# A change to a kernel

A Trainium2 kernel in raw Bass. Each change is traced through the code before it is run; then its result is given, and at the end why.

## The inputs

From the reference program:

~~~python
D_MODEL = 1024
BATCH = 1
SEQ = 256
DEPTH = 2
N_MIXERS = 2
POOL_WINDOWS = (2, 4, 8, 16)
N_POOL_GROUPS = len(POOL_WINDOWS)
POOL_GROUP_DIM = D_MODEL // N_POOL_GROUPS
HEAD_DIM = 64
N_HEADS = D_MODEL // HEAD_DIM
DIL_CONFIGS = ((128, 1), (512, 4), (2048, 16))
N_DIL_GROUPS = len(DIL_CONFIGS)
ATTN_WIDTH = N_HEADS * HEAD_DIM
QKV_WIDTH = N_DIL_GROUPS * 3 * ATTN_WIDTH
D_FF = 2816
MACARON_WEIGHT = 0.5
ALPHA = (2.0 * DEPTH) ** 0.25
BETA = (8.0 * DEPTH) ** -0.25
LN_EPS = 1e-5
MASK_VALUE = -1e30
CTX_LEN = 256
GRID_W = 64
EPS = 1e-6
N_MOD = 9
FNET_GROUPS = 4
FNET_GROUP_DIM = 128
FNET_DIM = FNET_GROUPS * FNET_GROUP_DIM
NA_HEADS = 8
NA_HEAD_DIM = 64
NA_DIM = NA_HEADS * NA_HEAD_DIM
NA_KH = 8
NA_KW = 16
AB_IN_DIM = FNET_DIM + 3 * NA_DIM
AB_OUT_DIM = FNET_DIM + NA_DIM
MLA_HEADS = 8
MLA_NOPE = 128
MLA_ROPE = 64
MLA_V = 128
MLA_Q_RANK = 384
MLA_KV_RANK = 128
MLA_IN_DIM = MLA_Q_RANK + MLA_KV_RANK + MLA_ROPE
ROPE_BASE = 10000.0
Q_BLOCK = 128
def setup_inputs(seed=0):
    out = dict(first_inputs(seed))
    for name, value in second_inputs(seed + 1).items():
        if name != "x":
            out[name + "_2"] = value
    return out
def setup_inputs(seed=0):
    import zlib
    import numpy as np
    out = dict(_drawn_inputs(seed))
    spreads = {}
    factors = {'norm_g_2': 8.0,
     'ab_rpb_2': 8.0,
     'mla_g_q_2': 8.0,
     'mla_g_kv_2': 24.094,
     'final_g_2': 7.884}
    for name, (base, spread) in spreads.items():
        noise = np.random.default_rng([zlib.crc32(name.encode()), seed]).standard_normal(out[name].shape)
        drawn = base * np.exp(spread * noise) if base else spread * noise
        out[name] = jnp.asarray(drawn.astype(out[name].dtype))
    for name, factor in factors.items():
        out[name] = (out[name] * factor).astype(out[name].dtype)
    return out
~~~

## The kernel

This version passes the check below. Parts that the changes do not touch are left out, as marked.

~~~python
from contextlib import ExitStack
import numpy as np
import concourse.bass as bass
from concourse import mybir
F32 = mybir.dt.float32
F32R = mybir.dt.float32r
ALU = mybir.AluOpType
ACT = mybir.ActivationFunctionType
AX_X = mybir.AxisListType.X
P = 128
S = 256
D = 1024
# ... lines 13 to 33 left out
RAW_SLOTS = 4
# ... lines 35 to 38 left out
class Dry:
    def op(self, *args, **kwargs):
        return self
    activation = tensor_tensor = tensor_scalar = scalar_tensor_tensor = tensor_copy = op
    tensor_reduce = reciprocal = memset = matmul = transpose = dma_start = then_inc = op
    preload_act_table_set = wait_ge = op
class Line:
    def __init__(self, e):
        self.e, self.seen = e, {}
    def wait_ge(self, sem, n):
        if sem is not None and self.seen.get(sem.name, 0) < n:
            self.seen[sem.name] = n
            self.e.wait_ge(sem, n)
class Marks:
    def __init__(self):
        self.value, self.count, self.sem, self.wet = {}, {}, {}, False
    def begin(self, make):
        self.sem = {name: make(name) for name in self.count}
        self.count = dict.fromkeys(self.count, 0)
        self.wet = True
    def mark(self, name, *events, by=1):
        self.count[name] = self.count.get(name, 0) + by
        for event in events:
            self.value[event] = (name, self.count[name])
        return self.sem.get(name), by
    def at(self, *event):
        if not self.wet:
            return None, 0
        name, n = self.value[event]
        return self.sem[name], n
class Attention:
    def __init__(self, k, tag, items, begin, keys, bufs, groups):
        self.tag, self.items, self.begin, self.keys, self.groups = tag, items, begin, keys, groups
        self.weights, self.turned, self.k = bufs[0:4], bufs[4:8], k
        self.slots = max(begin) + 4
    def due(self, slot, after):
        return [i for i, s in enumerate(self.begin) if s + after == slot]
# ... lines 76 to 84 stand in the diff
        self.marks = Marks()
        self.plan = []
        self.points = {}
        self.use = {}
        self.col = {}
        self.row_plan = [
            [(0, "ln_gain", 48), (48, "ln_bias", 48)],
            [(0, "norm_g_2", 48), (48, "pool_scale", 8), (56, "final_g_2", 8), (64, "mla_g_q_2", 3),
             (67, "mla_g_kv_2", 1), (68, "c_2", 8), (76, "c_ctx_2", 8)],
            [(0, "ada_b_2.0", 72)],
            [(0, "ada_b_2.1", 72)],
        ]
        for g, parts in enumerate(self.row_plan):
            for r0, name, n in parts:
                self.col[name] = g * P + r0
        self.row_sizes = [parts[-1][0] + parts[-1][2] for parts in self.row_plan]
        w = {}
        for i in range(DEPTH):
            w[2 * i] = [a[f"ffn1_w_{k}"][i] for k in ("gate", "up", "down")]
            w[2 * i + 1] = [a[f"ffn2_w_{k}"][i] for k in ("gate", "up", "down")]
            w[4 + 2 * i] = [a[f"ffn_w_{k}_2"][i, 0] for k in ("gate", "up", "down")]
            w[5 + 2 * i] = [a[f"ffn_w_{k}_2"][i, 1] for k in ("gate", "up", "down")]
        self.ffn_w = w
        self.ffn_n = [S, S, S, S, 2 * S, 2 * S, 2 * S, S]
    def gain(self, name, i):
        c = self.col[name] + i
        return self.m["cols"][:, c:c + 1]
    def ps(self, *key):
# ... lines 113 to 122 left out
    def attention_buffers(self):
        buf = self.m["tmp"][:, 2048:4096].rearrange("p (i n) -> p i n", i=4)
        return buf, [buf[:, 0, :], buf[:, 1, :], self.m["exp"][:, :]]
# ... lines 126 to 130 left out
    def dilated_attention(self):
        items = [(hq, c, t) for hq in range(4) for c in range(2) for t in range(2)]
        begin = [9 * hq + (2 * c + t) * (2 if hq < 3 else 1) for hq, c, t in items]
        return Attention(self, "dil", items, begin, [512] * 16, [self.m["tmp"][:, i * 512:(i + 1) * 512] for i in range(8)],
                         [(hq * 2 + c, t, 2) for hq, c, t in items])
# ... lines 136 to 160 left out
class Pe:
    def __init__(self, k, e):
        self.k, self.m, self.q, self.mark, self.at = k, k.m, Line(e), k.marks.mark, k.marks.at
        self.taken = self.ticks = 0
        self.ring, self.user = list(range(8)), {}
        self.period = 5
        self.halves = [(layer, n, half) for layer in range(DEPTH) for n in range(N_MOD * D // 512)
                       for half in range(2)]
        self.norming = None
    def bank(self, *key, alone=None):
# ... lines 171 to 174 left out
        if not self.k.marks.wet:
# ... lines 176 to 180 left out
    def take(self, src, parts=None):
# ... lines 182 to 184 left out
        if not self.k.marks.wet:
# ... lines 186 to 189 left out
    def point(self, name, ahead):
        if not self.k.marks.wet:
            self.k.points.setdefault(len(self.k.plan) + ahead, []).append(name)
    def mm(self, out, lhs, rhs, start=True, stop=True, *events):
        done = self.q.e.matmul(out, lhs, rhs, start=start, stop=stop)
        if events:
            done.then_inc(*self.mark("product", *events))
    def mm3(self, out, w, x, start, stop, *events):
        self.mm(out, w[0], x[0], start, False)
        self.mm(out, w[0], x[1], False, False)
        self.mm(out, w[1], x[0], False, stop, *events)
    def transpose(self, out, in_, *events):
        n = in_.shape[0]
        done = self.q.e.transpose(out, in_, self.m["ident"][0:n, 0:n])
        if events:
            done.then_inc(*self.mark("product", *events))
    def accumulate(self, hi, lo, out, n_k, x, events, order=None, midway=None):
        for i, c in enumerate(order or range(n_k)):
# ... lines 208 to 210 left out
            for j, o in enumerate(out):
# ... lines 212 to 221 left out
    def project(self, tag, w_dram, n_out, x, n, backwards=False, order=None, epoch=None):
        view = w_dram.rearrange("(k p) n -> p k n", p=P)
        width = min(2 * P, n_out)
        for c0 in sorted(range(0, n_out, width), reverse=backwards):
            unit, hi, lo = self.take(view[:, :, c0:c0 + width])
            keys = [(*tag, c0 // P + i) for i in range((width + P - 1) // P)]
            if self.norming and n == 2 * S:
                self.start_product(unit, hi, lo, epoch, keys)
            else:
                self.product(unit, hi, lo, hi.shape[1], x, n, keys, order)
    def product(self, unit, hi, lo, n_k, x, n, keys, order=None):
        banks = [self.bank(*key) for key in keys]
        events = [[("full", key)] for key in keys]
# ... lines 235 to 237 left out
    def start_product(self, unit, hi, lo, epoch, keys):
        banks = [self.bank(*key) for key in keys]
        self.accumulate(hi, lo, [b[:, 0:S] for b in banks], DC, self.inputs(epoch, 0, S), [(), ()],
                        midway=self.advance)
        events = [[("full", keys[0])], [("full", keys[1]), ("used", unit)]]
# ... lines 243 to 249 left out
    def mean(self, name, s, total):
        ps = self.bank("mean", name, s)
        self.q.wait_ge(*self.at("ones"))
        self.q.wait_ge(*self.at("total", name, s))
        self.mm(ps[:, 0:S], self.m["mean_w"][:, :], total, True, True, ("full", ("mean", name, s)))
    def tick(self):
# ... lines 256 to 259 left out
        if not self.k.marks.wet:
# ... lines 261 to 263 left out
        if half:
# ... lines 265 to 268 left out
            for j in range(4):
                for c in range(2):
                    self.mm(ps[:, 2 * j + c:2 * j + c + 1], acc[:, c, j * P:(j + 1) * P],
                            self.m["ones"][:, 0:1], True, True,
                            *([("full", ("ada", layer, n))] if j == 3 and c == 1 else ()))
    def setup(self):
        self.q.wait_ge(*self.at("ident"))
# ... lines 276 to 283 left out
    def columns(self):
        self.q.wait_ge(*self.at("rows"))
        ps = self.bank("cols")
        for g, n in enumerate(self.k.row_sizes):
            self.transpose(ps[:, g * P:g * P + n], self.m["stat"][0:n, 3, g * P:(g + 1) * P],
                           *([("full", ("cols",))] if g == 3 else ()))
    def ffn(self, i, epoch, out_norm, both_norm=None):
# ... lines 291 to 296 left out
        for g, (first, last) in enumerate(self.k.groups(n)):
            for f0 in range(first, last, 2):
# ... lines 299 to 306 left out
                for name in names:
                    w = gate if name == "gate" else up
                    keys = [(name, i, f0), (name, i, f0 + 1)]
                    unit, hi, lo = self.take(w[:, :, f0 * P:f0 * P + 2 * P])
                    if self.norming:
                        self.start_product(unit, hi, lo, epoch, keys)
                    else:
                        self.product(unit, hi, lo, DC, x, n, keys)
# ... lines 315 to 319 left out
            for d0 in range(0, DC - 2 if streams else DC, 2):
                keys = [("down", i, g, d0), ("down", i, g, d0 + 1)]
                banks = [self.bank(*key) for key in keys]
                for f0, f1 in parts:
# ... lines 324 to 326 left out
                    for d in range(2):
                        events = ([("full", keys[d])] if f1 == last else []) + ([("used", unit)] if d else [])
# ... lines 329 to 342 left out
    def down_by_stream(self, i, g, first, last, down, both_norm):
# ... lines 344 to 346 left out
        for s in BOTH:
            keys = [("down", i, g, DC - 2, s), ("down", i, g, DC - 1, s)]
            banks = [self.bank(*key) for key in keys]
            for (f0, f1), (unit, hi, lo) in zip(parts, units):
                for d in range(2):
                    events = ([("full", keys[d])] if f1 == last else []) + \
# ... lines 353 to 376 left out
    def variance(self, name):
        square = self.k.tmp_chunks()[:, :, S:2 * S]
        ps = self.bank("var", name)
        for d in range(DC):
            self.q.wait_ge(*self.at("square", name, d // 2))
            self.mm(ps[:, 0:S], self.m["mean_w"][:, :], square[:, d, :], d == 0, d == DC - 1,
# ... lines 383 to 401 left out
    def attend(self, tag, items, scores, parts, width, values):
        buf, exps = self.k.attention_buffers()
        for step in range(len(items) + 3):
            if step < len(items):
                scores(items[step], self.bank("scores", tag, step), ("full", ("scores", tag, step)))
            i = step - 2
            if 0 <= i < len(items):
                ps = self.bank("turned", tag, i)
                self.q.wait_ge(*self.at("exp", tag, i))
                n_p = parts(items[i])
                for c in range(n_p):
                    self.transpose(ps[:, c * P:(c + 1) * P], exps[i % 3][:, c * P:(c + 1) * P],
                                   *([("full", ("turned", tag, i))] if c == n_p - 1 else ()))
            i = step - 3
            if i >= 0:
                turned = buf[:, 2 + i % 2, :]
                ps = self.bank("values", tag, i)
                self.q.wait_ge(*self.at("free", ("turned", tag, i)))
                n_p = parts(items[i])
                for c, v in enumerate(values(items[i])):
                    self.mm(ps[:, 0:width], turned[:, c * P:(c + 1) * P], v, c == 0, c == n_p - 1,
                            *([("full", ("values", tag, i))] if c == n_p - 1 else ()))
    def attend_slot(self, att, slot, scores, values):
        tag = att.tag
        for i in att.due(slot, 0):
            banks = [self.bank("scores", tag, i, j) for j in range(2)]
            scores(att.items[i], banks, [("full", ("scores", tag, i, j)) for j in range(2)])
        for i in att.due(slot, 2):
# ... lines 430 to 440 stand in the diff
                self.bank("attended", tag, group, alone=7)
            self.q.wait_ge(*self.at("free", ("turned", tag, i, 0)))
            self.q.wait_ge(*self.at("free", ("turned", tag, i, 1)))
            events = [("values", tag, i)] + ([("full", ("attended", tag, group))] if place == places - 1 else [])
            values(att.items[i], i, self.k.ps("attended", tag, group), place, events)
    def turn_rows(self, tag, n_tiles, n_chunks, last_item):
        rows = self.m["tmp"][:, 0:2048].rearrange("p (t n) -> p t n", t=n_tiles)
        self.q.wait_ge(*self.at("free", ("values", *last_item)))
        for c in range(n_chunks):
            ps = self.bank("rows", tag, c)
            for t in range(n_tiles):
                self.transpose(ps[:, t * P:(t + 1) * P], rows[:, t, c * P:(c + 1) * P],
                               *([("full", ("rows", tag, c))] if t == n_tiles - 1 else ()))
    def value_rows(self, tag, w_dram, x, n_tiles):
        n_k, n = w_dram.shape[0] // P, w_dram.shape[1]
        view = w_dram.rearrange("(k p) n -> p k n", p=P)
        width = min(UNIT // n_k, 512, n)
        for c0 in range(0, n, width):
            unit, hi, lo = self.take(view[:, :, c0:c0 + width])
            for t in range(n_tiles):
                ps = self.bank("v", *tag, c0, t)
                tok = slice(t * P, (t + 1) * P)
                for c in range(n_k):
                    xh, xl = x(c)
                    self.mm(ps[:, 0:width], xh[:, tok], hi[:, c, :], c == 0, False)
                    self.mm(ps[:, 0:width], xh[:, tok], lo[:, c, :], False, False)
                    events = [("full", ("v", *tag, c0, t))] + ([("used", unit)] if t == n_tiles - 1 else [])
                    self.mm(ps[:, 0:width], xl[:, tok], hi[:, c, :], False, c == n_k - 1,
                            *(events if c == n_k - 1 else ()))
    def dilated_mixer(self, epoch):
# ... lines 471 to 474 left out
        att = self.k.dilated_attention()
        def scores(item, banks, events):
# ... lines 477 to 479 left out
            for g, k0, n, col in ((0, 0, S, 0), (1, t * P, P, S), (2, t * P, P, S + P)):
                for j in range(2):
                    r = slice(j * HEAD, (j + 1) * HEAD)
                    self.mm(banks[j][:, col:col + n], qT[r, g, c, t * P:(t + 1) * P], kT[r, g, c, k0:k0 + n],
                            True, True, *([events[j]] if g == 2 else ()))
        def values(item, i, out, place, events):
            hq, c, t = item
            v = self.k.dilated_buffers(hq)[2]
            for n, (tile, g) in enumerate(((0, 0), (1, 0), (t, 1), (t, 2))):
                for j in range(2):
                    e = (2 * c + j) * HEAD
                    self.mm(out[j * HEAD:(j + 1) * HEAD, place * P:(place + 1) * P], v[:, tile, g, e:e + HEAD],
                            att.turned[(2 * i + j) % 4][:, n * P:(n + 1) * P], n == 0, n == 3,
                            *(events if n == 3 and j == 1 else ()))
        self.ring.remove(7)
        slot = -9
        for hq in range(HEADS // 4):
            for g in range(DIL_GROUPS):
                for which in range(3):
# ... lines 499 to 503 left out
                    self.attend_slot(att, slot, scores, values)
                    slot += 1
        for slot in range(slot, att.slots):
            self.attend_slot(att, slot, scores, values)
# ... lines 508 to 510 left out
    def fourier_na_mixer(self, epoch):
# ... lines 512 to 521 left out
        for g in range(4):
            for t in range(4):
                ps = self.bank("spec", g, t)
                self.mm(ps[:, 0:256], uT[:, g, t * P:(t + 1) * P], dft_d, True, True,
# ... lines 526 to 534 left out
        for g in range(4):
            ps = self.bank("four", g)
            for s in BOTH:
                for i, (c, f) in enumerate(((0, 0), (1, 0), (0, 1), (1, 1))):
                    self.mm(ps[:, s * S:(s + 1) * S], spec[:, 2 * s + c, g, f * P:(f + 1) * P],
# ... lines 540 to 543 left out
        def scores(item, ps, event):
# ... lines 545 to 547 left out
            self.mm(ps[:, 0:n_keys], qT[r:r + HEAD, c, t * P:(t + 1) * P], kT[r:r + HEAD, c, k0:k0 + n_keys],
# ... lines 549 to 556 left out
    def project_gated(self, epoch, w_dram, norm):
# ... lines 558 to 564 left out
        for s in BOTH:
            keys = [("na_out", DC - 2, s), ("na_out", DC - 1, s)]
            banks = [self.bank(*key) for key in keys]
            events = [[("full", keys[0])], [("full", keys[1])] + ([("used", unit)] if s else [])]
# ... lines 569 to 571 left out
    def latent_sum(self, name, first, n_chunks, n):
        ps = self.bank("sum", name)
        self.q.wait_ge(*self.at("latent_square", name))
        for i in range(n_chunks):
            self.mm(ps[:, 0:n], self.m["mean_w"][:, :], self.m["work"][:, first + i * n:first + (i + 1) * n],
                    i == 0, i == n_chunks - 1, *([("full", ("sum", name))] if i == n_chunks - 1 else ()))
    def mla_mixer(self, epoch):
# ... lines 579 to 590 left out
        ps = self.bank("kr")
        self.mm(ps[:, 0:n], b["dup"], b["kr"][0:ROPE, :], True, True, ("full", ("kr",)))
        ps = self.bank("kr_turned")
        self.mm(ps[:, 0:S], b["dup_rotate"], b["kr"][0:ROPE, 0:S], True, True, ("full", ("kr_turned",)))
# ... lines 595 to 597 left out
        for j in range(MLA_HEADS // 2):
# ... lines 599 to 611 left out
            self.mm(ps[:, 0:S], b["rotate"], b["spare"][:, 0:S], True, True, ("full", ("rotated", j)))
# ... lines 613 to 623 left out
        def scores(item, ps, event):
            t, h = item
            r = (h % 2) * ROPE
            self.mm(ps[:, 0:n], b["qn"][:, h, t * P:(t + 1) * P], b["kn"][:, h, :], True, False)
            self.mm(ps[:, 0:n], b["qr"][r:r + ROPE, h // 2, t * P:(t + 1) * P], b["kr"][r:r + ROPE, :],
# ... lines 629 to 643 left out
    def program(self):
        self.setup()
        self.ffn(0, "x0", "ln0")
        self.variance("ln0")
        self.pool_mixer("ln0")
        self.variance("ln1")
        self.ffn(1, "ln1", "ln2")
        self.variance("ln2")
        self.ffn(2, "ln2", "ln3")
        self.variance("ln3")
        self.dilated_mixer("ln3")
        self.variance("ln4")
        self.ffn(3, "ln4", "ln5")
        self.period = 2
        self.ffn(4, "r40", None, "rA")
        self.fourier_na_mixer("rA")
        self.ffn(5, "rB", None, "rC")
        self.ffn(6, "rC", None, "rD")
        self.mla_mixer("rD")
        self.ffn(7, "rE", "rF")
        self.finish()
class Act:
    def __init__(self, k, e):
        self.k, self.m, self.q, self.mark, self.at = k, k.m, Line(e), k.marks.mark, k.marks.at
        self.taken = self.split = self.place = 0
        self.norming = None
        self.tmp_free, self.stat_free, self.h_free, self.in_free = [], [], [], []
        self.chunk_free = {}
        self.x = {}
# ... lines 673 to 742 left out
    def columns(self):
        ps, cols = self.k.ps("cols"), self.m["cols"]
        self.q.wait_ge(*self.at("full", ("cols",)))
        for g, n in enumerate(self.k.row_sizes):
# ... lines 747 to 753 left out
    def ffn(self, i, out_norm, streams=(0,), both=None):
# ... lines 755 to 757 left out
        for g, (first, last) in enumerate(self.k.groups(n)):
# ... lines 759 to 900 left out
    def attend(self, tag, items, keys, biased, scale):
        m = self.m
        buf, exps = self.k.attention_buffers()
        for step in range(len(items) + 3):
            if step < len(items):
                n = keys(items[step])
                p = exps[step % 3][:, 0:n]
                src = p if biased(items[step]) else self.k.ps("scores", tag, step)[:, 0:n]
                neg, total = (m["soft"][:, i, step % 4:step % 4 + 1] for i in (1, 2))
                self.q.wait_ge(*self.at("neg_peak", tag, step))
                self.free([("full", ("turned", tag, step - 3))] if step > 2 else self.tmp_free)
                events = [("exp", tag, step)] + ([] if biased(items[step]) else [("free", ("scores", tag, step))])
                self.q.e.activation(p, src, ACT.Exp, bias=neg, scale=scale, accum_out=total).then_inc(
                    *self.mark("exp", *events))
            i = step - 2
            if 0 <= i < len(items):
                n = keys(items[i])
                self.q.wait_ge(*self.at("full", ("turned", tag, i)))
                self.free([("full", ("values", tag, i - 2))] if i > 1 else self.tmp_free)
                self.q.e.activation(buf[:, 2 + i % 2, 0:n], self.k.ps("turned", tag, i)[:, 0:n], ACT.Copy).then_inc(
                    *self.mark("weights", ("free", ("turned", tag, i))))
    def attend_slot(self, att, slot, biased, scale, attended):
        tag = att.tag
        for i in att.due(slot, 1):
            n = att.keys[i]
            for j in range(2):
                self.q.wait_ge(*self.at("neg_peak", tag, i, j))
                self.free([("full", ("turned", tag, i - 2, j))] if i > 1 else self.tmp_free)
                self.q.e.activation(att.weights[(2 * i + j) % 4][:, 0:n], self.k.ps("scores", tag, i, j)[:, 0:n],
                                    ACT.Exp, bias=att.soft(i, j, 1), scale=scale,
                                    accum_out=att.soft(i, j, 2)).then_inc(
                    *self.mark("exp", ("exp", tag, i, j), ("free", ("scores", tag, i, j))))
        for i in att.due(slot, 2):
            n = att.keys[i]
            for j in range(2):
                self.q.wait_ge(*self.at("full", ("turned", tag, i, j)))
                self.free([("values", tag, i - 2)] if i > 1 else self.tmp_free)
                self.q.e.activation(att.turned[(2 * i + j) % 4][:, 0:n], self.k.ps("turned", tag, i, j)[:, 0:n],
                                    ACT.Copy).then_inc(*self.mark("weights", ("free", ("turned", tag, i, j))))
        for i in att.due(slot, 3):
# ... lines 941 to 962 left out
    def dilated_mixer(self):
        quad = 4 * HEAD
        entry_free = self.h_free
        att = self.k.dilated_attention()
# ... lines 967 to 970 left out
        slot = -9
        for hq in range(HEADS // 4):
            qT, kT, v = self.k.dilated_buffers(hq)
            for g in range(DIL_GROUPS):
                self.h_free = entry_free if hq < 2 else [("full", ("scores", "dil", 4 * hq - 5, 1))]
                for which, dst, factor in ((0, qT, HEAD ** -0.5), (1, kT, 1.0)):
# ... lines 977 to 982 left out
                    self.attend_slot(att, slot, True, 1.0, attended)
                    slot += 1
                self.h_free = entry_free if hq < 2 else [("values", "dil", 4 * hq - 5)]
                self.value_rows(("dil", hq, g), D, quad, 2, lambda t, g=g: v[:, t, g, :])
                self.attend_slot(att, slot, True, 1.0, attended)
                slot += 1
        for slot in range(slot, att.slots):
            self.attend_slot(att, slot, True, 1.0, attended)
# ... lines 991 to 1131 left out
    def program(self):
        self.setup()
        self.ffn(0, "ln0")
        self.layer_norm("ln0", 0)
        self.pool_mixer()
        self.layer_norm("ln1", 1)
        self.ffn(1, "ln2")
        self.layer_norm("ln2", 2)
        self.ffn(2, "ln3")
        self.layer_norm("ln3", 3, permuted=True)
        self.dilated_mixer()
        self.layer_norm("ln4", 4)
        self.ffn(3, "ln5")
        self.ffn(4, "rA", BOTH, ("rA", 0, 1, 3))
        self.fourier_na_mixer()
        self.ffn(5, "rC", BOTH, ("rC", 1, 0, 0))
        self.ffn(6, "rD", BOTH, ("rD", 1, 1, 3))
        self.mla_mixer()
        self.rms_mod("rE", 1, 6)
        self.ffn(7, "rF")
        self.finish()
class Dve:
    def __init__(self, k, e):
        self.k, self.m, self.q, self.mark, self.at = k, k.m, Line(e), k.marks.mark, k.marks.at
        self.taken = self.split = self.place = self.ticks = 0
        self.period = 5
        self.halves = [(layer, n, half) for layer in range(DEPTH) for n in range(N_MOD * D // 512)
                       for half in range(2)]
        self.norming = None
        self.tmp_free, self.stat_free, self.h_free, self.in_free = [], [], [], []
        self.x = {}
# ... lines 1163 to 1182 left out
    def ada_products(self, layer, n, half):
# ... lines 1184 to 1189 left out
        for c_k in range(4):
            for c in range(2):
# ... lines 1192 to 1195 left out
                if half == c_k == 0:
                    self.q.e.tensor_scalar(o, w, factor, None, ALU.mult).then_inc(*self.mark("ada_added", *events))
                else:
                    self.q.wait_ge(*self.at("ada_part", layer, n, *((half, c_k - 1) if c_k else (0, 3)), c))
                    self.q.e.scalar_tensor_tensor(o, w, factor, o, ALU.mult, ALU.add).then_inc(
# ... lines 1201 to 1212 left out
            self.q.e.tensor_tensor(self.m["mod"][:, layer, 4 * n:4 * n + 4, :],
                                   ps[:, 0:8].rearrange("p (j c) -> p j c", c=2), bias, ALU.add).then_inc(
                *self.mark("mod", ("free", ("ada", layer, n)), ("mod", layer, n)))
# ... lines 1216 to 1232 left out
    def rms_gain(self, name, layer, i, scale):
# ... lines 1234 to 1237 left out
        self.q.e.scalar_tensor_tensor(self.m["gain"][:, :, :], self.m["mod"][:, layer, scale * DC:scale * DC + DC, :],
                                      1.0, norm_g, ALU.add, ALU.mult).then_inc(*self.mark("gain", ("gain", name)))
    def variance(self, name, s, key, factor, eps, t0, n=S):
# ... lines 1241 to 1243 left out
        self.q.e.tensor_scalar(v, self.k.ps(*key)[:, 0:n], factor, eps, ALU.mult, ALU.add).then_inc(
            *self.mark("variance", ("variance", name, s), ("free", key)))
    def newton(self, name, s, t0, n=S):
        v, y, t = (self.m["stat"][:, i, t0:t0 + n] for i in range(3))
        self.q.wait_ge(*self.at("rough_root", name, s))
        self.q.e.scalar_tensor_tensor(t, v, -0.5, y, ALU.mult, ALU.mult).then_inc(
            *self.mark("newton", ("newton", name, s, 0)))
        self.q.wait_ge(*self.at("newton", name, s, 0))
        self.q.e.tensor_tensor(t, t, y, ALU.mult).then_inc(*self.mark("newton", ("newton", name, s, 1)))
        self.q.wait_ge(*self.at("newton", name, s, 1))
        self.q.e.scalar_tensor_tensor(y, t, 1.5, y, ALU.add, ALU.mult).then_inc(
            *self.mark("newton", ("root", name, s)))
    def rms_chunks(self, name, norm, layer, shift, s, chunks):
# ... lines 1257 to 1259 left out
        for i, d in enumerate(chunks):
# ... lines 1261 to 1264 left out
            self.q.e.scalar_tensor_tensor(tmp[:, d, tok], self.m["x"][:, d, tok], g, y, ALU.mult, ALU.mult).then_inc(
# ... lines 1266 to 1301 left out
    def add_scaled(self, event, key, d, src, norm):
        x = self.m["x"][:, d, 0:S]
        self.q.wait_ge(*self.at(*self.x[0, d]))
        self.q.e.scalar_tensor_tensor(x, x, ALPHA, src, ALU.mult, ALU.add).then_inc(
# ... lines 1306 to 1308 left out
    def add_gated(self, layer, slot, event, key, d, streams, norm):
        ps = self.k.ps(*key)
        self.q.wait_ge(*self.at("full", key))
        self.q.wait_ge(*self.at("mod", layer, 2 * slot + 1))
        for s in streams:
            x = self.m["x"][:, d, s * S:s * S + S]
            gate = self.m["mod"][:, layer, slot * DC + d, s:s + 1]
# ... lines 1316 to 1318 left out
            self.q.e.scalar_tensor_tensor(x, p, gate, x, ALU.mult, ALU.add).then_inc(*self.mark("x_added", *events))
# ... lines 1320 to 1343 left out
    def ffn(self, i, out_norm, streams=(0,), gated=None, both=None):
# ... lines 1345 to 1347 left out
        for g, (first, last) in enumerate(self.k.groups(n)):
            for f0 in range(first, last, 2):
# ... lines 1350 to 1364 left out
                for f in (f0, f0 + 1):
# ... lines 1366 to 1369 left out
                    self.q.e.scalar_tensor_tensor(h32, s, 0.5, self.k.ps("up", i, f)[:, 0:n], ALU.mult,
                                                  ALU.mult).then_inc(*self.mark("h32", ("free", ("up", i, f))))
# ... lines 1372 to 1428 left out
    def layer_norm(self, name, index, permuted=False, split=True, meanwhile=None, feed=None):
# ... lines 1430 to 1444 left out
        for d in range(DC):
# ... lines 1446 to 1448 left out
            self.q.e.tensor_tensor(c, c, y, ALU.mult).then_inc(*self.mark("normed", ("normed", name, d)))
            if d % 2 == 0:
                self.q.wait_ge(*self.at("normed", name, d))
                self.q.e.tensor_scalar(x[:, d, :], c, gain, bias, ALU.mult, ALU.add).then_inc(
# ... lines 1453 to 1482 left out
    def pool_mixer(self):
# ... lines 1484 to 1487 left out
        inverse = self.m["const"][:, 0:4 * S].rearrange("p (g t) -> p g t", g=4)
# ... lines 1489 to 1491 left out
        def window(d):
# ... lines 1493 to 1508 left out
            inv = inverse[:, g, :][:, None, :].broadcast_to([P, 2, S])
# ... lines 1510 to 1512 left out
            self.q.e.tensor_tensor(stat, src[:, :, first:first + S], inv, ALU.mult).then_inc(
# ... lines 1514 to 1538 left out
    def attend(self, tag, items, keys, bias, scale, width, out):
        m = self.m
        _, exps = self.k.attention_buffers()
        for step in range(len(items) + 3):
            if step < len(items):
                item, n = items[step], keys(items[step])
                p, ps = exps[step % 3][:, 0:n], self.k.ps("scores", tag, step)
                peak, neg = (m["soft"][:, i, step % 4:step % 4 + 1] for i in range(2))
                self.q.wait_ge(*self.at("full", ("scores", tag, step)))
                src = ps[:, 0:n]
                if bias(item, None, None, None):
                    self.free([("full", ("turned", tag, step - 3))] if step > 2 else self.tmp_free)
                    bias(item, p, ps, ("free", ("scores", tag, step)))
                    self.q.wait_ge(*self.at("free", ("scores", tag, step)))
                    src = p
                self.q.e.tensor_reduce(peak, src, AX_X, ALU.max).then_inc(*self.mark("peak", ("peak", tag, step)))
                self.q.wait_ge(*self.at("peak", tag, step))
                self.q.e.tensor_scalar(neg, peak, -scale, None, ALU.mult).then_inc(
                    *self.mark("neg_peak", ("neg_peak", tag, step)))
            i = step - 3
            if i >= 0:
                key = ("values", tag, i)
                total, inv = (m["soft"][:, c, i % 4:i % 4 + 1] for c in (2, 3))
                self.q.wait_ge(*self.at("exp", tag, i))
                self.q.e.reciprocal(inv, total).then_inc(*self.mark("inverse", ("inverse", tag, i)))
                self.q.wait_ge(*self.at("full", key))
                self.q.wait_ge(*self.at("inverse", tag, i))
                self.free(self.tmp_free)
                self.q.e.tensor_scalar(out(items[i]), self.k.ps(*key)[:, 0:width], inv, None, ALU.mult).then_inc(
                    *self.mark("attended", ("free", key)))
    def attend_slot(self, att, slot, bias, scale, attended):
        tag = att.tag
        for i in att.due(slot, 0):
            n = att.keys[i]
            for j in range(2):
                ps = self.k.ps("scores", tag, i, j)
                self.q.wait_ge(*self.at("full", ("scores", tag, i, j)))
                if bias:
                    bias(att.items[i], j, ps, ("biased", tag, i, j))
                    self.q.wait_ge(*self.at("biased", tag, i, j))
                self.q.e.tensor_reduce(att.soft(i, j, 0), ps[:, 0:n], AX_X, ALU.max).then_inc(
                    *self.mark("peak", ("peak", tag, i, j)))
# ... lines 1581 to 1596 stand in the diff
                attended(group)
    def turn_rows(self, tag, n_tiles, n_chunks, chunk0, name, streams):
        n = n_tiles * P
        for c in range(n_chunks):
            hi, lo = (self.m[w][:, chunk0 + c, 0:n] for w in ("in_hi", "in_lo"))
            self.q.wait_ge(*self.at("in_hi", name, chunk0 + c, 0))
            self.free(self.in_free)
            self.q.e.tensor_tensor(lo, self.k.ps("rows", tag, c)[:, 0:n], hi.bitcast(F32), ALU.subtract).then_inc(
                *self.mark("in_lo", ("free", ("rows", tag, c)), *(("in", name, chunk0 + c, s) for s in streams)))
        self.tmp_free = [("full", ("rows", tag, n_chunks - 1))]
    def value_rows(self, k_rows, n):
        for _ in range(0, n, min(UNIT // (k_rows // P), 512, n)):
            self.take()
    def dilated_mixer(self):
        quad = 4 * HEAD
        dist = self.m["const"][:, 4 * S:].rearrange("p (t n) -> p t n", t=2)
        att = self.k.dilated_attention()
        tok = slice(S, 2 * S)
        self.q.wait_ge(*self.at("block1"))
        def bias(item, j, ps, event):
            hq, c, t = item
            slope = 2.0 ** (-8.0 * (4 * hq + 2 * c + j + 1) / 48)
            self.q.e.scalar_tensor_tensor(ps[:, :], dist[:, t, :], -float(slope), ps[:, :], ALU.mult,
                                          ALU.add).then_inc(*self.mark("biased", event))
        def attended(chunk):
            hi, lo = (self.m[w][:, chunk, tok] for w in ("in_hi", "in_lo"))
            self.q.wait_ge(*self.at("in_hi", "dil_rows", chunk, 1))
            self.q.e.tensor_tensor(lo, self.k.ps("attended", "dil", chunk)[:, 0:S], hi.bitcast(F32),
                                   ALU.subtract).then_inc(
                *self.mark("in_lo", ("free", ("attended", "dil", chunk)), ("in", "dil_rows", chunk, 1)))
        slot = -9
        for hq in range(HEADS // 4):
            for _ in range(3 * DIL_GROUPS):
                self.take()
                self.attend_slot(att, slot, bias, 1.0, attended)
                slot += 1
        for slot in range(slot, att.slots):
            self.attend_slot(att, slot, bias, 1.0, attended)
# ... lines 1635 to 1699 left out
    def latent_norm(self, name, tag, width, n, chunks, his, los):
# ... lines 1701 to 1703 left out
        for c, chunk in enumerate(chunks):
            self.q.wait_ge(*self.at("root", name, 0))
            self.q.wait_ge(*self.at("full", ("sum", tag)))
            self.q.e.scalar_tensor_tensor(chunk, chunk, self.k.gain(f"mla_g_{tag}_2", c), y, ALU.mult,
                                          ALU.mult).then_inc(*self.mark("latent", ("latent", tag, c)))
# ... lines 1709 to 1712 left out
    def mla_mixer(self):
# ... lines 1714 to 1728 left out
        self.q.e.tensor_tensor(spare[:, 0:S], self.k.ps("kr_turned")[:, 0:S], b["sin"], ALU.mult).then_inc(
            *self.mark("rope_part", ("free", ("kr_turned",))))
        self.q.e.tensor_copy(kr[:, S:n], self.k.ps("kr")[:, S:n]).then_inc(*self.mark("rope_part"))
        self.q.e.tensor_tensor(kr[:, 0:S], self.k.ps("kr")[:, 0:S], b["cos"], ALU.mult).then_inc(
# ... lines 1733 to 1736 left out
        for j in range(MLA_HEADS // 2):
# ... lines 1738 to 1742 left out
            self.q.e.tensor_tensor(t, self.k.ps("rotated", j)[:, 0:S], b["sin"], ALU.mult).then_inc(
                *self.mark("rope_part", ("free", ("rotated", j))))
            self.q.wait_ge(*self.at("free", ("uq", j, 2)))
            self.q.e.tensor_tensor(o, spare[:, 0:S], b["cos"], ALU.mult).then_inc(
# ... lines 1747 to 1766 left out
    def finish(self):
        self.variance("rF", 0, ("mean", "rF", 0), 1.0, RMS_EPS, 0)
        self.newton("rF", 0, 0)
        y = self.m["stat"][:, 1, 0:S]
        for d in range(DC):
            x = self.m["x"][:, d, 0:S]
            self.q.wait_ge(*self.at("root", "rF", 0))
            self.q.e.scalar_tensor_tensor(x, x, self.k.gain("final_g_2", d), y, ALU.mult, ALU.mult).then_inc(
                *self.mark("final", ("scaled", d)))
    def program(self):
        self.setup()
        self.ffn(0, "ln0")
        self.layer_norm("ln0", 0)
        self.pool_mixer()
        self.layer_norm("ln1", 1)
        self.ffn(1, "ln2")
        self.layer_norm("ln2", 2)
        self.ffn(2, "ln3")
        self.layer_norm("ln3", 3, permuted=True)
        self.dilated_mixer()
        self.layer_norm("ln4", 4)
        self.ffn(3, "ln5")
        self.period = 2
        self.ffn(4, "rA", BOTH, (0, 2), ("rA", 0, 1, 3, 4))
        self.fourier_na_mixer()
        self.ffn(5, "rC", BOTH, (0, 8), ("rC", 1, 0, 0, 1))
        self.ffn(6, "rD", BOTH, (1, 2), ("rD", 1, 1, 3, 4))
        self.mla_mixer()
# ... lines 1795 to 1800 stand in the diff
    def load(self, i):
        parts, _, _, _ = self.k.plan[i]
        slot = i % RAW_SLOTS
        if i >= RAW_SLOTS:
            _, _, j, ada = self.k.plan[i - RAW_SLOTS]
            if ada:
                self.q.wait_ge(*self.at("ada_read", i - RAW_SLOTS))
            else:
                self.q.wait_ge(*self.at("lo", j))
        for first, src in parts:
            n = src.shape[1] * src.shape[2]
            dst = self.m["raw"][slot][:, first:first + n].rearrange("p (a b) -> p a b", b=src.shape[2])
            self.q.e.dma_start(dst, src).then_inc(*self.mark(f"raw{slot}_landed", ("raw", i), by=16))
    def setup(self):
        k, m, tok = self.k, self.m, self.k.tok()
        x, ctx = (k.a[n].rearrange("b (t p) d -> p (b t) d", p=P) for n in ("x", "ctx_2"))
        self.q.e.dma_start(tok[:, 0], x).then_inc(*self.mark("tokens_landed", ("tokens", 0), by=16))
        self.q.e.dma_start(m["ident"][:, :], k.a["k_ident"]).then_inc(*self.mark("ident_landed", ("ident",), by=16))
        for i in range(RAW_SLOTS):
            self.load(i)
        for g, parts in enumerate(k.row_plan):
            for r0, name, n in parts:
                self.q.e.dma_start(m["stat"][r0:r0 + n, 3, g * P:(g + 1) * P], k.a[name]).then_inc(
                    *self.mark("rows_landed", ("rows",), by=16))
        self.q.e.dma_start(tok[:, 1], ctx).then_inc(*self.mark("context_landed", ("tokens", 1), by=16))
        self.q.e.dma_start(m["const"][:, :], k.a["k_block1"]).then_inc(*self.mark("table_landed", ("block1",), by=16))
    def rpb(self):
        pad = self.m["rpb"]
# ... lines 1829 to 1851 left out
    def program(self):
        self.setup()
        for i in range(RAW_SLOTS, len(self.k.plan)):
            for name in self.k.points.get(i, ()):
                if name == "rpb":
                    self.rpb()
                elif name == "mixer":
                    self.mixer()
                else:
                    self.bias(int(name[4:]))
            self.load(i)
        self.q.wait_ge(*self.at("free", ("out", DC - 1)))
        rows = self.m["work"][:, 0:2048].rearrange("p (t n) -> p t n", t=2)
        self.q.e.dma_start(self.k.out.rearrange("b (t p) d -> p (b t) d", p=P), rows).then_inc(
            *self.mark("out_landed", ("stored",), by=16))
        self.q.wait_ge(*self.at("stored"))
def build_program(nc, a, out):
    with ExitStack() as ctx:
        place = [nc.sbuf_base + (-nc.sbuf_base) % 64]
        def at(name, shape, dtype, offset):
            return nc.alloc_sbuf_tensor_at(name, shape, dtype, offset=offset)
# ... lines 1873 to 1880 left out
        m["x"] = sb("x", [P, DC, 2 * S])
        m["in_hi"] = sb("in_hi", [P, DC, 2 * S], F32R)
        m["in_lo"] = sb("in_lo", [P, DC, 2 * S], F32R)
        base = room(4 * 2 * H_CHUNKS * S)
        m["h_hi"] = at("h_hi", [P, H_CHUNKS * S], F32R, base)
        m["h_lo"] = at("h_lo", [P, H_CHUNKS * S], F32R, base + 4 * H_CHUNKS * S)
        m["work"] = at("work", [P, 2 * H_CHUNKS * S], F32, base)
        m["raw"] = [sb(f"raw{i}", [P, UNIT]) for i in range(RAW_SLOTS)]
        m["hi"] = [sb(f"hi{i}", [P, UNIT], F32R) for i in range(SPLIT_SLOTS)]
        m["lo"] = [sb(f"lo{i}", [P, UNIT], F32R) for i in range(SPLIT_SLOTS)]
        base = room(4 * DC * 2 * S)
        m["tmp"] = at("tmp", [P, DC * 2 * S], F32, base)
        m["latent"] = at("latent", [P, 2560], F32R, base + 4 * 1536)
        m["const"] = sb("const", [P, 2048])
        m["ident"] = sb("ident", [P, P])
        m["mean_w"] = sb("mean_w", [P, P])
        m["stat"] = sb("stat", [P, 4, 2 * S])
        m["cols"] = sb("cols", [P, 512])
        m["mod"] = sb("mod", [P, DEPTH, MODC, 2])
        m["gain"] = sb("gain", [P, DC, 2])
        m["c_silu"] = sb("c_silu", [P, DC, 2])
        m["soft"] = sb("soft", [P, 4, 8])
        m["exp"] = sb("exp", [P, 512])
        m["rpb"] = sb("rpb", [NA_HEADS * RPB_H, P])
        m["ada_acc"] = sb("ada_acc", [P, 2, 512])
        m["ones"] = sb("ones", [P, 1])
        m["banks"] = [ctx.enter_context(nc.psum_tensor(f"bank{i}", [P, 512], F32)) for i in range(8)]
        k = Shared(nc, a, out, m)
# ... lines 1909 to 1919 stand in the diff
    f32 = np.float32
    t = np.arange(S)
    inverse = []
    for w in (2, 4, 8, 16):
        lo, hi = np.clip(t - w // 2, 0, S), np.clip(t + w // 2, 0, S)
        inverse.append(1.0 / (hi - lo))
    inverse = np.broadcast_to(np.concatenate(inverse)[None], (P, 4 * S))
    order = np.array([c * 16 + b * 4 + a for a in range(4) for b in range(4) for c in range(16)])
    dist = np.abs(order[:, None] - order[None, :]).astype(np.float64)
    same = lambda n: order[:, None] % n == order[None, :] % n
    d0 = np.where(dist <= 64, dist, FAR)
    d1, d2 = (np.where(same(n), dist, FAR) for n in (4, 16))
    d1, d2 = d1 * 2.0 ** (-8 / 3), d2 * 2.0 ** (-16 / 3)
    tiles = []
    for i in range(2):
        r = slice(i * P, (i + 1) * P)
        tiles.append(np.concatenate([d0[r], d1[r, r], d2[r, r]], axis=1))
    block1 = np.concatenate([inverse] + tiles, axis=1).astype(f32)
    ang = 2 * np.pi * np.outer(np.arange(P), np.arange(P)) / P
    dft_d = np.concatenate([np.cos(ang), np.sin(ang)], axis=1) / np.sqrt(P)
    ang = 2 * np.pi * (np.outer(np.arange(S), np.arange(S)) % S) / S
    dft_n = np.stack([np.cos(ang), -np.sin(ang)], axis=1) / np.sqrt(S)
    dft_n = dft_n.reshape(2, P, 2, S).transpose(1, 0, 2, 3).reshape(P, 4 * S)
    col = t % GRID_W
    start = np.clip(col - 8, 0, GRID_W - 16)
    seen = (col[None, :] >= start[:, None]) & (col[None, :] < start[:, None] + 16)
    mask = np.where(seen, 0.0, -1e30).reshape(2, P, S).transpose(1, 0, 2).reshape(P, 2 * S)
    mixer = np.concatenate([dft_d, dft_n, mask], axis=1).astype(f32)
# ... lines 1948 to 1994 left out
~~~

## The check

Each version is built for the chip and then run in the instruction-level simulator with its race detector on. The run must end, and the outputs must be finite and agree with the reference within bounds. A version can fail by a data race, a semaphore race, a deadlock, NaN or inf, wrong values, a read of memory that it has not written, or a refusal by the build. The simulator fills memory that was never written with NaN and refuses most reads of bytes that still belong to an earlier tile. The race detector takes semaphore waits and drains, with what follows from them, as order. Queue order serves between TensorE's matmuls and transposes, except in the row-tile case below; on another engine it does not order a compute instruction's write after an earlier compute instruction's read, whatever the distance. It also counts as data races, when nothing orders them, two engines on one PSUM bank and 32-partition quadrant, reads included; two matmuls from different row tiles of one tiling mode into one bank and quadrant; and two Pool instructions in which different Q7 cores both read or both write the same 16 partitions, the cores being counted from each operand's start partition. A wait on an engine's compute instruction covers its earlier compute instructions. Most reads of SBUF or PSUM bytes last written under another tensor's name are refused, padding included.

## Change 1, to the kernel above

~~~diff
--- before.py
+++ after.py
@@ -76,9 +76,6 @@
     def soft(self, i, j, what):
         at = (2 * i + j) % 8
         return self.k.m["soft"][:, what, at:at + 1]
-    def diagonal(self, i, j):
-        at = (2 * i + j) % 4
-        return self.k.m["exp"][:, at * P:(at + 1) * P]
 class Shared:
     def __init__(self, nc, a, out, m):
         self.nc, self.a, self.out, self.m = nc, a, out, m
@@ -430,11 +427,10 @@
             n_p = att.keys[i] // P
             for j in range(2):
                 ps = self.bank("turned", tag, i, j)
-                self.q.wait_ge(*self.at("diagonal", tag, i, j))
+                self.q.wait_ge(*self.at("divided", tag, i, j))
                 for c in range(n_p):
-                    self.mm(ps[:, c * P:(c + 1) * P], att.weights[(2 * i + j) % 4][:, c * P:(c + 1) * P],
-                            att.diagonal(i, j), True, True,
-                            *([("full", ("turned", tag, i, j))] if c == n_p - 1 else ()))
+                    self.transpose(ps[:, c * P:(c + 1) * P], att.weights[(2 * i + j) % 4][:, c * P:(c + 1) * P],
+                                   *([("full", ("turned", tag, i, j))] if c == n_p - 1 else ()))
         for i in att.due(slot, 3):
             group, place, places = att.groups[i]
             if place == 0:
@@ -1581,16 +1577,6 @@
                 self.q.wait_ge(*self.at("peak", tag, i, j))
                 self.q.e.tensor_scalar(att.soft(i, j, 1), att.soft(i, j, 0), -scale, None, ALU.mult).then_inc(
                     *self.mark("neg_peak", ("neg_peak", tag, i, j)))
-        for i in att.due(slot, 1):
-            for j in range(2):
-                self.q.wait_ge(*self.at("exp", tag, i, j))
-                self.q.e.reciprocal(att.soft(i, j, 3), att.soft(i, j, 2)).then_inc(
-                    *self.mark("inverse", ("inverse", tag, i, j)))
-                self.q.wait_ge(*self.at("inverse", tag, i, j))
-                if i > 1:
-                    self.q.wait_ge(*self.at("full", ("turned", tag, i - 2, j)))
-                self.q.e.tensor_scalar(att.diagonal(i, j), self.m["ident"][:, :], att.soft(i, j, 3), None,
-                                       ALU.mult).then_inc(*self.mark("diagonal", ("diagonal", tag, i, j)))
         for i in att.due(slot, 3):
             group, place, places = att.groups[i]
             if place == places - 1:
@@ -1795,6 +1781,18 @@
         self.rms_mod("rE", 1, 2, 6, 7)
         self.ffn(7, "rF", (0,), (1, 8))
         self.finish()
+class Pool:
+    def __init__(self, k, e):
+        self.k, self.q, self.mark, self.at = k, Line(e), k.marks.mark, k.marks.at
+    def divide(self, att):
+        for i, n in enumerate(att.keys):
+            for j in range(2):
+                p = att.weights[(2 * i + j) % 4][:, 0:n]
+                self.q.wait_ge(*self.at("exp", att.tag, i, j))
+                self.q.e.tensor_scalar(p, p, att.soft(i, j, 2), None, ALU.divide).then_inc(
+                    *self.mark("divided", ("divided", att.tag, i, j)))
+    def program(self):
+        self.divide(self.k.dilated_attention())
 class Sp:
     def __init__(self, k, e):
         self.k, self.m, self.q, self.mark, self.at = k, k.m, Line(e), k.marks.mark, k.marks.at
@@ -1909,11 +1907,13 @@
         Pe(k, Dry()).program()
         Act(k, Dry()).program()
         Dve(k, Dry()).program()
+        Pool(k, Dry()).program()
         Sp(k, Dry()).program()
         k.marks.begin(lambda name: ctx.enter_context(nc.semaphore(name)))
         block = ctx.enter_context(nc.Block())
         block.sync(lambda e: Sp(k, e).program())
         block.scalar(lambda e: Act(k, e).program())
+        block.gpsimd(lambda e: Pool(k, e).program())
         block.vector(lambda e: Dve(k, e).program())
         block.tensor(lambda e: Pe(k, e).program())
 def tables():
~~~

### Trace

1. Hunks in order.
 - `Attention.diagonal` goes. It gave views of `m["exp"]`, [128,128] at (2i+j)%4.
 - In `Pe.attend_slot`, the wait on `diagonal` becomes a wait on `divided`, and the four matmuls against the diagonal become four `transpose` calls into the same `turned` bank.
 - In `Dve.attend_slot`, the block at `due(slot, 1)` goes: the wait on `exp`, the reciprocal into soft row 3, the wait on `inverse`, the wait on `full turned(i-2)`, and the write of the diagonal.
 - A new class `Pool` divides `att.weights` in place by soft row 2, incrementing `divided`.
 - `build_program` adds the dry pass and `block.gpsimd`.

2. Arithmetic. Formerly out = weights.T @ diag(1/total), so column q of the result (query q) was scaled by 1/total[q]. Now row q of the weights is divided by total[q], then transposed. Element [k,q] is w[q,k]/total[q] in both forms. `soft(i, j, 2)` is the `accum_out` of the same exp that wrote the 512 columns, and the Pool loop covers `[:, 0:n]` with n = 512 from `att.keys`. Could a chunk miss the division? PE reads c = 0..3, columns 0..511. All are divided.

3. Operands of the new instructions. Pool reads and writes `m["tmp"]` (SBUF, F32) and reads a [128,1] F32 scalar in SBUF, so neither operand is in PSUM. The output of `transpose` is an F32 PSUM bank, its input is F32 and `ident[0:128, 0:128]` is F32; each chunk is 128 columns inside one 512-column bank. `attend` transposes F32 `exps` in the same form. Is `ALU.divide` with a per-partition scalar legal on GpSimd? The Trainium skill does not say; a build refusal remains a small possibility.

4. Names and semaphores. `Pe` runs dry first, and there `at` returns `(None, 0)`, so `divided` need not exist yet. `Pool(k, Dry())` runs before `marks.begin`, using `wait_ge` and `tensor_scalar`, both in `Dry`, with `then_inc` returning the object. Marks run (0,0)→1, (0,1)→2, (1,0)→3, ..., (7,1)→16, ..., (15,1)→32. `begin` resets the counts and the wet pass repeats them. Only Pool increments `divided`, so no other increment can meet a wait. `diagonal` disappears from the marks while `divided` appears, which keeps the number of semaphores level. `inverse` still exists through `Dve.attend`.

5. First trip, i = 0, begin slot 0. PE writes the scores; DVE biases, reduces and marks `neg_peak`. At slot 1 ACT writes weights[0] and weights[1], marking `exp`. Pool waits on `exp` for (0,0), divides weights[0], and then does the same for (0,1). At slot 2 PE waits `divided` = 1, then 2, and transposes. The read after write between ACT and Pool is closed by `wait_ge(*self.at("exp", att.tag, i, j))`, and the one between Pool and PE by the wait on `divided`.

6. Reuse of weights. Item 2 uses (4+j)%4 = j, the buffers of item 0. ACT waits `("full", ("turned", tag, 0, j))` before writing, which PE raises after its wait on `divided(0,j)`. So ACT's write follows both Pool's access and PE's read. A middle trip, i = 7, uses weights 2 and 3 last held by item 5, and ACT's wait is on turned(5). The last, i = 15, follows turned(13). Pool to Pool on one buffer is ordered as well: divided(i) → turned(i) → exp(i+2) → Pool. Every Pool operand starts at partition 0, so the same Q7 core handles the same partitions in both instructions; the GPSIMD page's warning about stale bytes from a different core does not arise.

7. Reuse of soft row 2. The slot is (2i+j)%8, so item i+4 overwrites item i. ACT's exp(i+4) first waits full turned(i+2,j). PE issued that after its own wait on divided(i+2,j), and that Pool increment covers the earlier divide of item i. Pool's scalar read is therefore ordered before the accumulator write.

8. The removed DVE wait on `exp` also ordered DVE against ACT. Who now orders DVE's write of soft row 1 for item i+4 after ACT's bias read in exp(i)? DVE waits `full scores(i+4)`. PE writes those scores at begin(i+4), and at begin(i)+2 it had waited divided(i,*). Begins: item 0 at 0, item 4 at 9; item 8 at 18, item 12 at 27; item 11 at 24, item 15 at 30. In every case begin(i+4) > begin(i)+2, so the chain exp(i) → divided(i) → PE → full scores(i+4) → DVE holds.

9. Row 0 needs care because DVE queue order does not place a write after an earlier read. DVE's `tensor_reduce` for i+4 overwrites the peak that the negation for i read. That negation increments `neg_peak(i)`, ACT waits on it before exp(i), and the chain of step 8 returns it to DVE. Ordered too. Row 3 is no longer written here; `attend` writes its own `inv` before reading it.

10. Score banks: the next PE write waits on `free scores`, which exp marks after the wait on `neg_peak`, so DVE's reads and bias writes are complete. The `turned` banks are requested in the same order as before and still freed by ACT's copy. No PSUM access was added on another engine, and DVE's removed block touched no PSUM.

11. Is there a cycle? Pool's `exp(i)` needs turned(i-2) from PE, which needs divided(i-2). In the dense part, at slot 29 ACT does exp(13) (begin 28), needing turned(11); PE issued that at slot 26. At slot 30 PE wants divided(13), supplied from exp(13). ACT's slot 30 then copies turned(13) after exp(14), which needs turned(12), issued by PE at slot 29. Every edge points to an earlier item or phase, and 32 increments meet 32 waits.

12. `m["exp"]` after the mixer: the first visible user is `attend` with `exps[2]`, written over `0:n` by ACT or by the bias. The fourier key counts and parts are left out, so whether `n_p * P` exceeds n there cannot be seen; `turned` is likewise copied over only `0:n` before `values` reads 128-wide chunks, which points to matching sizes. No printed line reads an old diagonal.

13. The end of the mixer: `tmp` is reused by later norms. The last values (15) wait on free turned(15), which comes after divided(15,*), so anything behind the last values or `attended` also covers Pool. The guards of lines 1635 onwards are left out. Pool itself ends after 32 instructions and touches nothing else.

14. Weighing. No printed access is unordered, and the values match algebraically. The riskiest new access is Pool's in-place write of the weights between ACT and PE, closed by the wait on `exp` before it, PE's wait on `divided` after it, and ACT's wait on `full turned(i-2)` for the reuse. What remains is the legality of a Pool divide and the unseen order after the mixer. The forecast is a pass.

Verdict before the run: it passes the check (chance of passing: 83 in 100).

### Result

The version was refused by the build.

~~~text
AssertionError: tensor_scalar on nc.gpsimd: op0=divide and op1=bypass must each be one of bypass, add, subtract, mult, max, min, is_equal, is_gt, is_ge, is_le, is_lt, the Pool engine's TENSOR_SCALAR op set (neuron-cc: NCC_IXCG966 "Instruction engine check failed (Pool)"; a bit-vector op pair is a Vector-engine-only form there, NCC_IBIR766). not_equal and the bit-vector ops run on nc.vector.tensor_scalar; divide, pow, mod and abs_max on neither engine's tensor_scalar
  line 1916, in build_program: block.gpsimd(lambda e: Pool(k, e).program())
  line 1916, in <lambda>: block.gpsimd(lambda e: Pool(k, e).program())
  line 1795, in program: self.divide(self.k.dilated_attention())
  line 1792, in divide: self.q.e.tensor_scalar(p, p, att.soft(i, j, 2), None, ALU.divide).then_inc(
~~~

## Trying a fix

The message says that `op0=divide` is outside the op set of the Pool engine's `tensor_scalar`, and that the Vector engine's `tensor_scalar` lacks it too. Its line 1792 is `self.q.e.tensor_scalar(p, p, att.soft(i, j, 2), None, ALU.divide).then_inc(`, which the change added; 1795 and 1916 only lead to it. It is refused at the first item of the wet pass, since `Dry` accepts any op. A repair has to supply the scaling with a listed op, such as `mult`, and so needs 1/total in SBUF. The removed DVE block made exactly that in soft row 3. Restoring only its `reciprocal` keeps Pool's in-place scaling and PE's transposes. Pool must then wait for `inverse`, whose DVE producer has already waited for `exp`. No other printed instruction uses `ALU.divide`.

~~~diff
--- before.py
+++ after.py
@@ -1578,4 +1578,9 @@
                 self.q.e.tensor_scalar(att.soft(i, j, 1), att.soft(i, j, 0), -scale, None, ALU.mult).then_inc(
                     *self.mark("neg_peak", ("neg_peak", tag, i, j)))
+        for i in att.due(slot, 1):
+            for j in range(2):
+                self.q.wait_ge(*self.at("exp", tag, i, j))
+                self.q.e.reciprocal(att.soft(i, j, 3), att.soft(i, j, 2)).then_inc(
+                    *self.mark("inverse", ("inverse", tag, i, j)))
         for i in att.due(slot, 3):
             group, place, places = att.groups[i]
@@ -1789,6 +1794,6 @@
             for j in range(2):
                 p = att.weights[(2 * i + j) % 4][:, 0:n]
-                self.q.wait_ge(*self.at("exp", att.tag, i, j))
-                self.q.e.tensor_scalar(p, p, att.soft(i, j, 2), None, ALU.divide).then_inc(
+                self.q.wait_ge(*self.at("inverse", att.tag, i, j))
+                self.q.e.tensor_scalar(p, p, att.soft(i, j, 3), None, ALU.mult).then_inc(
                     *self.mark("divided", ("divided", att.tag, i, j)))
     def program(self):
~~~

`mult` is in the printed op set, and weights times 1/total keeps the values. Waiting for `inverse` orders Pool after ACT's exp through DVE. Row 3 is rewritten for item i+4 only after exp(i+4), which follows turned(i+2), divided(i+2) and so Pool's read for item i; row 2 follows the same chain. DVE waits for `exp` where the original did, so no cycle appears. What remains is a second fault in left-out lines after the mixer. Chance of passing: 90 in 100.

The patched version passed the check.

The run confirms that the build now accepts Pool's in-place `mult` and that the check passes; it was not run on a chip. The patch cures the fault for the check and adds no more order than the new read needs. It gives up part of the change: DVE again forms each reciprocal after waiting on `exp`. The diagonal and its matmuls stay gone. No other printed place needs mending.

## Why change 1 failed

The rule comes from the message: both operations of a `tensor_scalar` must be in the op set of the engine that issues it. `Dry.op` accepts any arguments, so only the real pass can object. Before the change the Vector engine formed a `reciprocal` and multiplied the identity by it, and PE's matmul against that diagonal normalised the weights; no printed line asked a `tensor_scalar` for a division.

On a chip. The build refuses this version, so no program exists and nothing reaches a chip.

The trace in hindsight. Step 3 went wrong. It asked "Is `ALU.divide` with a per-partition scalar legal on GpSimd?", left the question open and carried on with "a build refusal remains a small possibility"; step 14 still forecast a pass.

The printed code held a warning. `ALU.divide` appears nowhere in the printed lines of the version before the change. The removed block formed `reciprocal(att.soft(i, j, 3), att.soft(i, j, 2))` and then used `ALU.mult`, and `Dve.attend` scales by `inv` in the same way. A first use of an operation, in the first Pool program of the printed code, deserved far more weight than "small". The code hints at this and only the message proves it.

The deciding steps on order, 6 and 11, recount correctly, and the patched version, which keeps Pool between ACT and PE, passed. Step 8 reasons about a DVE that no longer waits on `exp`; the patched version brings that wait back, so its run does not test that step alone.

To carry over. When a change gives a `tensor_scalar` a new operation or a new engine, check both of its operations against that engine's permitted set before tracing order, and do not count a dry pass that accepts every call as evidence that they are legal.
